# A change to a kernel

A Trainium2 kernel in Tile for eight cores. Each change is traced through the code before it is run; then its result is given, and at the end why.

## The inputs

From the reference program:

~~~python
D_MODEL = 1024
BATCH = 1
SEQ = 512
DEPTH = 1
GDN_HEADS = 8
GDN_HEAD_DIM = 128
GDN_WIDTH = GDN_HEADS * GDN_HEAD_DIM
CONV_WIDTH = 4
GDN_CHUNK = 64
FOX_HEADS = 16
FOX_HEAD_DIM = 64
FOX_WIDTH = FOX_HEADS * FOX_HEAD_DIM
FOX_BLOCK = 128
D_FF = -(-8 * D_MODEL // (3 * 256)) * 256
EPS = 1e-6
IN_SPLITS = (
    GDN_WIDTH, GDN_WIDTH, GDN_WIDTH,
    GDN_WIDTH,
    GDN_HEADS, GDN_HEADS,
    FOX_WIDTH, FOX_WIDTH, FOX_WIDTH,
    FOX_HEADS,
    FOX_WIDTH,
    D_MODEL, D_MODEL,
)
D_IN = sum(IN_SPLITS)
kernel_name = "hybrid_gdn_fox_gated_merge"
_drawn_inputs = setup_float32
def setup_float32(seed: int = 0) -> dict:
    key = jax.random.key(0)
    ks = jax.random.split(key, 20)
    f32 = jnp.float32
    def dense(k, fan_in, fan_out):
        return jax.random.normal(k, (DEPTH, fan_in, fan_out), f32) * fan_in ** -0.5
    def gain(k, n):
        return 1.0 + 0.02 * jax.random.normal(k, (DEPTH, n), f32)
    x = jax.random.normal(ks[0], (BATCH, SEQ, D_MODEL), f32)
    dt = jnp.exp(jax.random.uniform(ks[5], (DEPTH, GDN_HEADS), f32,
                                    minval=np.log(1e-3), maxval=np.log(1e-1)))
    return {
        "x": x,
        "norm_mix_w": gain(ks[1], D_MODEL),
        "w_in": dense(ks[2], D_MODEL, D_IN),
        "conv_w": jax.random.normal(ks[3], (DEPTH, CONV_WIDTH, 3 * GDN_WIDTH), f32) * CONV_WIDTH ** -0.5,
        "a_log": jnp.log(jax.random.uniform(ks[4], (DEPTH, GDN_HEADS), f32, minval=1.0, maxval=16.0)),
        "dt_bias": dt + jnp.log(-jnp.expm1(-dt)),
        "gdn_norm_w": gain(ks[6], GDN_HEAD_DIM),
        "fox_f_bias": jax.random.uniform(ks[7], (DEPTH, FOX_HEADS), f32, minval=1.0, maxval=4.0),
        "w_branch_a": dense(ks[8], GDN_WIDTH, D_MODEL),
        "w_branch_b": dense(ks[9], FOX_WIDTH, D_MODEL),
        "w_out": dense(ks[10], D_MODEL, D_MODEL),
        "norm_ffn_w": gain(ks[11], D_MODEL),
        "w_gate": dense(ks[12], D_MODEL, D_FF),
        "w_up": dense(ks[13], D_MODEL, D_FF),
        "w_down": dense(ks[14], D_FF, D_MODEL),
        "norm_final_w": 1.0 + 0.02 * jax.random.normal(ks[15], (D_MODEL,), f32),
    }
def setup_float32(seed=0):
    import zlib
    import numpy as np
    out = dict(_drawn_inputs(seed))
    spreads = {}
    factors = {'norm_mix_w': 4.354, 'gdn_norm_w': 8.0, 'norm_ffn_w': 13.378, 'norm_final_w': 8.189}
    for name, (base, spread) in spreads.items():
        noise = np.random.default_rng([zlib.crc32(name.encode()), seed]).standard_normal(out[name].shape)
        drawn = base * np.exp(spread * noise) if base else spread * noise
        out[name] = __import__('jax').numpy.asarray(drawn.astype(out[name].dtype))
    for name, factor in factors.items():
        out[name] = (out[name] * factor).astype(out[name].dtype)
    return out
def setup_inputs():
    return {k: jnp.asarray(v).astype(jnp.bfloat16) for k, v in setup_float32(0).items()}
~~~

## The kernel

This version passes the check below. Parts that the changes do not touch are left out, as marked.

~~~python
import numpy as np
import ml_dtypes
from concourse import mybir, bass
AF = mybir.ActivationFunctionType
OP = mybir.AluOpType
BF = mybir.dt.bfloat16
F32 = mybir.dt.float32
AX = ("core_a", "core_b", "hbm")
GRP = [list(range(8))]
def input_shard_spec():
    return {
        "w_gate": (None, None, AX),
# ... lines 13 to 18 left out
def _consts():
    i = np.arange(128)
    ident = np.eye(128)
    triu = (i[:, None] <= i[None, :]).astype(np.float32)
    sl = (i[:, None] > i[None, :]).astype(np.float32)
    cm = np.where(i[None, :] > i[:, None], -1e30, 0.0)
    masks = []
    for b in (1, 2, 4, 8, 16, 32, 64):
        j, c = i[:, None], i[None, :]
        m = (j // (2 * b) == c // (2 * b)) & ((c // b) % 2 == 1) & ((j // b) % 2 == 0)
        masks.append(m.astype(np.float32))
    big = np.stack([triu, sl, cm] + masks, 1).reshape(128, -1)
    return ident.astype(ml_dtypes.bfloat16), big.astype(ml_dtypes.bfloat16)
def kernel(tc, ins, outs):
# ... lines 33 to 36 left out
    V, A, PE, G = nc.vector, nc.scalar, nc.tensor, nc.gpsimd
# ... lines 38 to 41 left out
    def mm(o, l, r, start, stop, tr=False):
        return PE.matmul(o, l, r, start=start, stop=stop, skip_group_check=True, is_transpose=tr or None)
    def act(o, i, f, **k):
        return A.activation(o, i, f, **k)
    def table(name):
        A.preload_act_table_set(name)
    NLE, EXP = "natural_log_exp_and_others", "exp_and_others"
    ET = mybir.EngineType
    with tc.sbuf_pool(name="sb", bufs=1) as sb, tc.psum_pool(name="ps", bufs=1) as ps, \
            tc.manual_schedule(engines={ET.PE, ET.Activation, nc.vector.engine}):
        def T(shape, dt, name, tag=None, bufs=None):
            tag = tag or SHARE.get(name)
            if tag is None:
                return sb.tile(shape, dt, name=name)
            return sb.tile(shape, dt, name=name, tag=tag, bufs=bufs or 1)
        SHARE = {}
        for tag, names in (
# ... lines 59 to 61 left out
                ("cb0", "junk1"), ("cb1", "junk3"), ("kq", "junk0"), ("uw", "junk2"),
                ("L3", "fw10"), ("L4", "fw11"), ("L5", "rso0"), ("L6", "rso1"), ("xt3", "gu00 gu02 gu11"), ("th_k", "thz"), ("th_v", "tho"), ("egb", "sq_q"),
                ("L0", "gu01"), ("L1", "gu10"), ("L2", "gu12"),
                ("PT", "fall"), ("xn0", "HT0"), ("xn1", "HT1")):
            for n in [tag] + names.split():
                SHARE[n] = tag
# ... lines 68 to 74 stand in the diff
        V.memset(eps[:, 0:1], 1e-6)
        V.memset(eps[:, 1:2], 5.12e-10)
        ones = T([128, 128], BF, "ones")
        V.memset(ones[:], 1.0)
        ones1k = T([128, 128], BF, "ones1k")
# ... lines 80 to 87 stand in the diff
        V.memset(sgn[:], -1.0)
        V.memset(sgn[:, :, 0:1], 1.0)
        coef = T([128, 4], F32, "coef")
# ... lines 91 to 96 left out
        warm = P("tu", [128, 512])
        def keep_warm(n):
            for _ in range(n):
# ... lines 100 to 102 left out
        ident = T([128, 128], BF, "ident")
# ... lines 104 to 118 left out
        nc.sync.dma_start(out=ident[:], in_=t_id[:, :])
# ... lines 120 to 131 left out
        load_w("fk", 5136)
        load_w("v", 2048)
        load_w("q", 0)
        load_w("fq", 4112)
        load_w("z", 3072)
        load_w("fv", 6160)
        load_w("fo", 7200)
        load_w("ma", 8224)
        load_w("mb", 9248)
# ... lines 141 to 144 left out
        wa = T([128, 8, 1024], BF, "wa")
        wb = T([128, 8, 1024], BF, "wb")
        wo = T([128, 8, 1024], BF, "wo")
        for t, nm in ((wb, "w_branch_b"), (wa, "w_branch_a"), (wo, "w_out")):
# ... lines 149 to 156 left out
        for h in range(2):
            for t, nm in ((wg, "w_gate"), (wu, "w_up")):
                nc.sync.dma_start(out=t[:, 4 * h:4 * h + 4, 0:352],
                                  in_=ins[nm][0][512 * h:512 * h + 512, :].rearrange("(k p) c -> p k c", p=128))
# ... lines 161 to 163 left out
        TRIU, SL, CM = big[:, 0, :], big[:, 1, :], big[:, 2, :]
# ... lines 165 to 173 left out
        pcl = P("tu", [128, 40])
        mm(pcl[:, 0:8], nrow[0:8, :], ident[0:8, 0:8], True, True)
        V.tensor_copy(cols[:, 0:8], pcl[:, 0:8])
        def flat(t):
            return t[:].rearrange("p a b -> p (a b)")
        def bcol(c, k, n=128):
            return c.unsqueeze(2).to_broadcast([128, k, n])
        pkh = [P("y", [128, 2, 128]) for _ in range(2)]
# ... lines 182 to 185 left out
        def x_scale(i):
            junk = T([128, 1024], BF, f"junk{i}")
            act(junk[:], xt[i][:], AF.Square, accum_out=ssx[:, i:i + 1])
            act(lnx[:, i:i + 1], ssx[:, i:i + 1], AF.Ln, scale=1.0 / 1024, bias=eps[:, 0:1])
            act(rsx[:, i:i + 1], lnx[:, i:i + 1], AF.Exp, scale=-0.5)
        def x_diag(i):
            dg = T([128, 128], BF, f"dg{i}", "dg", 2)
            V.tensor_scalar(dg[:], ident[:], rsx[:, i:i + 1], None, OP.mult)
            dgs.append(dg)
        def x_tr(i):
            pts = [P("x" if i % 2 == 0 else "tu", [128, 4, 128]) for _ in range(2)]
# ... lines 197 to 200 left out
        def x_ev(i, pts, hh, on_act):
            if on_act:
                for k in range(4):
                    act(xnT[i][:, 4 * hh + k, :], pts[hh][:, k, :], AF.Copy, scale=nmw[:, 4 * hh + k:4 * hh + k + 1])
            else:
                V.tensor_tensor(xnT[i][:, 4 * hh:4 * hh + 4, :], pts[hh][:], bcol(nmw[:, 4 * hh:4 * hh + 4], 4), OP.mult)
        pads = {}
        for name in ("k", "v", "q"):
            pads[name] = T([128, 3 + 512], BF, "pad_" + name)
            V.memset(pads[name][:, 0:3], 0.0)
# ... lines 211 to 216 stand in the diff
        x_scale(0)
        x_diag(0)
        p0 = x_tr(0)
# ... lines 220 to 226 left out
        pcl2 = P("tu", [128, 40])
        mm(pcl2[:, 8:20], cwr[0:12, :], ident[0:12, 0:12], True, True)
        mm(pcl2[:, 20:37], nfr[0:17, :], ident[0:17, 0:17], False, True)
        act(coef[:, 0:1], alog[:], AF.Exp)
# ... lines 231 to 241 left out
        A.copy(pads["k"][:, 3:259], flat(pkh[0]))
# ... lines 243 to 247 left out
        pg = P("tu", [128, 4, 4])
        k_tile(2)
        for i in range(3):
            g_tile(i)
        diag = T([128, 12, 128], BF, "diag")
# ... lines 253 to 262 stand in the diff
        G.tensor_scalar(hgw[:], gnw, 0.5, None, OP.mult)
        hnfw = T([128, 8], F32, "hnfw")
        G.tensor_scalar(hnfw[:], nfw, 0.5, None, OP.mult)
        fq = [T([128, 512], BF, f"fq{h}") for h in range(2)]
        G.memset(fq[0][64:128, :], 0.0)
        G.memset(fq[1][0:64, :], 0.0)
        VV = [T([128, 4, 128], BF, f"V{h}") for h in range(2)]
        G.memset(VV[0][:, :, 64:128], 0.0)
        G.memset(VV[1][:, :, 0:64], 0.0)
        cqq = T([128, 128], BF, "cqq")
        G.memset(cqq[:], 1.28e-4)
        def proj_chunks(name, p, swap=False):
            for i in range(4):
                for k in range(8):
                    l, r = (xnT[i][:, k, :], ws[name][:, k, :]) if swap else (ws[name][:, k, :], xnT[i][:, k, :])
                    mm(p[:, i, :], l, r, i == 0 and k == 0, k == 7)
# ... lines 279 to 297 stand in the diff
        ecol = T([128, 3, 4], F32, "ecol")
        sk = T([128, 4], F32, "sk")
        r2 = T([128, 4], F32, "r2")
        nbr2 = T([128, 4], F32, "nbr2")
        rk = T([128, 4], F32, "rk")
# ... lines 303 to 305 left out
        def gates():
# ... lines 307 to 309 left out
            V.tensor_tensor(zt[:], pg[:], bias4[:].unsqueeze(1).to_broadcast([128, 4, 4]), OP.add)
            V.scalar_tensor_tensor(flat(na), flat(zt), -1.0, flat(zt), OP.mult, OP.min)
            act(na[:], na[:], AF.Exp)
            act(na[:], na[:], AF.Ln, bias=1.0)
            V.tensor_tensor(zt[:], zt[:], sgn[:], OP.mult)
            V.scalar_tensor_tensor(flat(zt), flat(zt), 0.0, flat(na), OP.max, OP.add)
# ... lines 316 to 321 stand in the diff
            sqk = T([128, 4, 128], BF, "sqk")
            c2["k"] = k2
            th = T([128, 512], BF, "th_k")
            pad = pads["k"]
            V.tensor_copy(pad[:, 259:515], flat(pkh[1]))
            gates()
            pcs = []
            def kconv(h):
                pc = P("tu", [128, 2, 128])
                for j in range(4):
                    mm(flat(pc), diag[:, 4 + j, :], pad[:, 256 * h + j:256 * h + j + 256], j == 0, j == 3)
                pcs.append(pc)
            kconv(0)
            yield 0.3
            kconv(1)
# ... lines 337 to 349 stand in the diff
            for h in range(2):
# ... lines 351 to 359 stand in the diff
            yield 1.2
            pG = P("tu", [128, 4, 128])
            pss = P("y", [128, 4])
            for n in range(4):
                mm(pss[:, n:n + 1], sqk[:, n, :], ones[:, 0:1], n == 0, True)
            for n in range(4):
                mm(pG[:, n, :], k2[:, n, :], k2[:, n, :], n == 0, True)
            V.tensor_scalar(sk[:], pss[:], 4e-6, None, OP.add)
            V.reciprocal(r2[:], sk[:])
            V.scalar_tensor_tensor(nbr2[:], r2[:], -1.0, beta[:], OP.mult, OP.mult)
            G.tensor_tensor(rk[:], sk[:], half4[:], OP.pow)
            yield 0.6
            L = [None] + [T([128, 4, 128], BF, f"L{lv}") for lv in range(1, 7)]
            TUs = [[T([128, 4, 128], BF, f"tu{g}_{i}") for i in range(2)] for g in range(2)]
            idb = ident[:].unsqueeze(1).to_broadcast([128, 2, 128])
            for g in range(2):
# ... lines 376 to 378 left out
                U1 = TUs[g][0][:, 2:4, :]
                V.tensor_tensor(U1, lt[:, gs, :], MASK[0].unsqueeze(1).to_broadcast([128, 2, 128]), OP.mult)
# ... lines 381 to 397 stand in the diff
                def ystage(g):
                    cur = TUs[g][(lv - 1) % 2]
                    pY = P("y", [128, 2, 128])
                    for c in range(2):
                        mm(pY[:, c, :], L[lv][:, 2 * g + c, :], cur[:, c, :], c == 0, True)
                    Y = T([128, 2, 128], BF, f"Y{lv}_{g}", f"Y{g}", 2)
                    (V.tensor_copy if g == 0 else A.copy)(Y[:], pY[:])
# ... lines 405 to 417 stand in the diff
                        yield FILL
            Uf.extend(TUs[n // 2][0][:, 2 + n % 2, :] for n in range(4))
        FILL = 0.5
        hrinv = T([128, 4], F32, "hrinv")
        br = T([128, 4], F32, "br")
        esr = T([128, 4], F32, "esr")
        egb = T([128, 4, 128], BF, "egb")
        qe = T([128, 4, 128], BF, "qe")
        vk = T([128, 4, 2, 128], BF, "vk")
        kq = T([128, 4, 2, 128], BF, "kq")
# ... lines 428 to 552 stand in the diff
                pu = P("tu", [128, 2, 128])
                mm(pu[:], Uf[n0 + c], vk[:, n0 + c, :, :], True, True)
                if c == 0:
                    V.tensor_scalar(uw[:, n0, :, :], pu[:], br[:, n0:n0 + 1], None, OP.mult)
                else:
                    act(uw[:, n0 + 1, :, :], pu[:], AF.Copy, scale=br[:, n0 + 1:n0 + 2])
            yield 0.5
        def gdn_tail_a(half):
            n0 = 2 * half
            pS = P("tu", [128, 2, 128])
            poa = P("tu", [128, 2, 128])
            if half == 0:
                pac = P("tu", [128, 2, 128])
                mm(pS[:, 0, :], kq[:, 0, 0, :], uw[:, 0, 0, :], True, True)
                mm(pac[:], uw[:, 1, 1, :], kq[:, 1, :, :], True, True)
                A.copy(S[1][:], pS[:, 0, :])
                V.scalar_tensor_tensor(at[:, 1, :], ident[:], ecol[:, 2, 1:2], pac[:, 0, :], OP.mult, OP.subtract)
                V.tensor_tensor(ct[:, 1, :], qe[:, 1, :], pac[:, 1, :], OP.subtract)
                mm(poa[:, 0, :], uw[:, 0, 0, :], kq[:, 0, 1, :], True, True)
                mm(poa[:, 1, :], uw[:, 1, 0, :], kq[:, 1, 1, :], False, False)
                mm(pS[:, 1, :], kq[:, 1, 0, :], uw[:, 1, 0, :], False, False)
                yield 0.6
                mm(pS[:, 1, :], at[:, 1, :], S[1][:], False, True)
                A.copy(S[2][:], pS[:, 1, :])
# ... lines 577 to 583 stand in the diff
                V.tensor_tensor(ct[:, 2, :], qe[:, 2, :], pac[:, 1, :], OP.subtract)
                V.tensor_tensor(ct[:, 3, :], qe[:, 3, :], pac3[:], OP.subtract)
                mm(poa[:, 0, :], uw[:, 2, 0, :], kq[:, 2, 1, :], True, False)
                mm(poa[:, 1, :], uw[:, 3, 0, :], kq[:, 3, 1, :], False, False)
                mm(pS[:, 0, :], kq[:, 2, 0, :], uw[:, 2, 0, :], True, False)
                yield 0.6
                mm(pS[:, 0, :], at[:, 2, :], S[2][:], False, True)
                A.copy(S[3][:], pS[:, 0, :])
                mm(poa[:, 0, :], S[2][:], ct[:, 2, :], False, True)
                yield 0.5
                mm(poa[:, 1, :], S[3][:], ct[:, 3, :], False, True)
            lo = 256 * half
            sq_o = T([128, 256], BF, f"sq_o{half}")
            act(sq_o[:], flat(poa), AF.Square)
            og = T([128, 256], BF, f"og{half}")
            V.scalar_tensor_tensor(og[:], flat(poa), hgw[:], zz[:, lo:lo + 256], OP.mult, OP.mult)
            tails[half] = sq_o, og
            yield 0.6
        tails = {}
        def gdn_tail_b(half):
            lo = 256 * half
            sq_o, og = tails[half]
            prs = P("tu", [128, 256])
            mm(prs[:], cqq[:], sq_q[:, lo:lo + 256], True, False)
            mm(prs[:], ones128[:], sq_o[:], False, True)
            rso = T([128, 256], F32, f"rso{half}")
# ... lines 610 to 616 stand in the diff
            while gens:
                for g in list(gens):
                    try:
                        next(g)
                    except StopIteration:
                        gens.remove(g)
        def seq(*gens):
            for g in gens:
                yield from g
        def par(*gens):
            gens = list(gens)
            while gens:
                for g in list(gens):
                    try:
                        yield next(g)
                    except StopIteration:
                        gens.remove(g)
        def weave(main, fill):
            for t in main:
                while t > 0:
                    c = next(fill, None)
# ... lines 638 to 645 stand in the diff
        def bcast(cc, i, dst, src, kind):
            kw = {"rearrange": "R p S f -> S p R f"} if kind == "a2a" else {"repeat": "R p f -> S p R f"}
            inc = cc.remote_dma_broadcast_einops(dst, src, remote_sem=cc.sems[i], **kw)
            cc.wait_inc(cc.sems[i], inc, acquire=[dst])
        def ymm(p, W_, r, start):
            for mt in range(8):
                for k in range(8):
# ... lines 653 to 660 stand in the diff
                mm(php[:, mt, :], xm[:, mt * 128:mt * 128 + 128], id2[:, 32 * half:32 * half + 32], mt == 0, False)
# ... lines 662 to 671 stand in the diff
                for k in range(8):
                    mm(php[:, mt, :], wo[:, k, mt * 128:mt * 128 + 128], y2[:, k, :], False, k == 7)
                if mt % 2:
                    yield 0.4
            h1w = T([128, 8, 32], BF, f"h1w{half}")
            V.tensor_tensor(h1w[:], php[:], bcol(hnfw[:], 8, 32), OP.mult)
            bcast(cc, s0, HT[half][:], flat(h1w), "ag")
            sqh = T([128, 8, 32], BF, f"sqh{half}")
            act(sqh[:], php[:], AF.Square, scale=0.5)
            act(h1[half][:], php[:], AF.Copy, scale=0.5)
            yield 0.6
            prh = P("y", [128, 32])
            for mt in range(8):
                mm(prh[:], ones1k[:], sqh[:, mt, :], mt == 0, mt == 7)
            rh = T([128, 32], F32, f"rh{half}")
            act(rh[:], prh[:], AF.Ln, bias=eps[:, 0:1])
            act(rh[:], rh[:], AF.Exp, scale=-0.5)
            bcast(cc, s1, rb[half][:], rh[:], "ag")
# ... lines 690 to 696 stand in the diff
                    if k == 3:
                        yield 0.5
# ... lines 699 to 701 left out
            V.tensor_tensor(gu[:], p[:], flat(rb[half]).unsqueeze(1).to_broadcast([128, 2, 256]), OP.mult)
            tg = T([128, 256], BF, f"tg{half}{f}", "tg", 2)
            act(tg[:], gu[:, 0, :], AF.Tanh, scale=0.5)
# ... lines 705 to 707 left out
            V.scalar_tensor_tensor(af[:], tg[:], 1.0, pr[:], OP.add, OP.mult)
# ... lines 709 to 714 left out
        def down(half, cc, s0):
            for j in range(2):
                dn = T([128, 8, 4, 32], BF, f"dn{half}{j}")
                for qq in range(2):
# ... lines 719 to 727 left out
                    else:
                        act(o, i, AF.Copy, scale=0.5)
                    yield 0.8
                bcast(cc, s0 + j, rd[half][j][:], dn[:].rearrange("p s q t -> p s (q t)"), "a2a")
        def final(half, cc, s0):
            fn = P("y", [128, 2, 4, 32])
            for j in range(2):
                mm(fn[:, j, :, :], ident[:], h1[half][:].rearrange("p (q j) f -> p j q f", j=2)[:, j, :, :], j == 0, False)
            for j in range(2):
                for R in range(8):
                    mm(fn[:, j, :, :], ident[:], rd[half][j][:, R, :], False, R == 7)
# ... lines 739 to 750 left out
            act(rf[:], prf[:], AF.Ln, bias=eps[:, 0:1])
            act(rf[:], rf[:], AF.Exp, scale=-0.5)
# ... lines 753 to 756 left out
            for j in range(2):
                mm(pf[:, j, :], fw[:, j, :, :].rearrange("p q t -> p (q t)"), ident[:], True, True, tr=True)
            fo_ = T([128, 2, 128], BF, f"fo_{half}")
            V.tensor_copy(fo_[:], pf[:])
            bcast(cc, s0, fall[half], flat(fo_), "ag")
            o = out[256 * half:256 * half + 256, :].rearrange("(r t) (q f) -> q t r f", t=32, q=4)
            for q in range(4):
# ... lines 764 to 790 stand in the diff
            drain(seq(ffn_f(0, 0), ffn_f(0, 1), ffn_f(0, 2)))
            f10 = ffn_f(1, 0)
            weave(down(0, cc, 0), f10)
            drain(seq(f10, ffn_f(1, 1), ffn_f(1, 2)))
            table(NLE)
            fl = final(0, cc, 4)
            next(fl)
            next(fl)
            d1 = down(1, cc, 2)
            drain(par(d1, fl))
            drain(final(1, cc, 5))
~~~

## The check

Each version is built for the chip and then run in the instruction-level simulator with its race detector on. The run must end, and the outputs must be finite and agree with the reference within bounds. A version can fail by a data race, a semaphore race, a deadlock, NaN or inf, wrong values, a read of memory that it has not written, or a refusal by the build. The simulator fills memory that was never written with NaN and refuses most reads of bytes that still belong to an earlier tile. Tile gives a tile its slot at its first write; tiles of one tag take their slots in the order in which the code first writes them, while other ready work may be reordered; a deadlock over slots is found when the kernel is built.

## Change 1, to the kernel above

~~~diff
--- before.py
+++ after.py
@@ -68,7 +68,7 @@
         _n = [0]
         def P(tag, shape, dt=F32):
             _n[0] += 1
-            return ps.tile(shape, dt, name=f"{tag}{_n[0]}", tag=tag, bufs={"tu": 4, "y": 2, "x": 2}[tag])
+            return ps.tile(shape, dt, name=f"{tag}{_n[0]}", tag=tag, bufs={"tu": 3, "y": 2, "x": 3}[tag])
         zero = T([128, 512], BF, "zero")
         V.memset(zero[:], 0.0)
         eps = T([128, 2], F32, "eps")
@@ -80,8 +80,6 @@
         V.memset(ones1k[:], 1.0 / 1024)
         ones128 = T([128, 128], BF, "ones128")
         V.memset(ones128[:], 1.0 / 128)
-        onesf = T([128, 128], F32, "onesf")
-        V.memset(onesf[:], 1.0)
         half4 = T([128, 4], F32, "half4")
         V.memset(half4[:], -0.5)
         sgn = T([128, 4, 4], F32, "sgn")
@@ -211,6 +209,7 @@
         gt = T([128, 4, 4], F32, "gt")
         beta = T([128, 4], F32, "beta")
         gtri = T([128, 4, 128], BF, "gtri")
+        ghl = T([128, 2, 4, 4], BF, "ghl")
         def g_tile(i):
             for k in range(8):
                 mm(pg[:, i, :], xnT[i][:, k, :], w4[:, k, :], i == 0 and k == 0, k == 7)
@@ -253,10 +252,6 @@
         for c in (1, 2, 0):
             G.tensor_tensor(diag[:, 4 * c:4 * c + 4, :], ident[:].unsqueeze(1).to_broadcast([128, 4, 128]),
                             bcol(cwc[:, 4 * c:4 * c + 4], 4), OP.mult)
-        triuf = T([128, 128], F32, "triuf")
-        G.tensor_copy(triuf[:], TRIU)
-        slf = T([128, 128], F32, "slf")
-        G.tensor_copy(slf[:], SL)
         id2 = T([128, 128], BF, "id2")
         G.tensor_scalar(id2[:], ident[:], 2.0, None, OP.mult)
         hgw = T([128, 1], F32, "hgw")
@@ -279,19 +274,6 @@
                 if i < 3:
                     yield 0.55
         c2 = {}
-        def conv(s, name, p, tag):
-            pad = pads[name]
-            A.copy(pad[:, 3:], flat(p))
-            yield 0.5
-            pc = P(tag, [128, 512])
-            for j in range(4):
-                mm(pc[:], diag[:, s * 4 + j, :], pad[:, j:j + 512], j == 0, j == 3)
-            th = T([128, 512], BF, "th_" + name)
-            act(th[:], pc[:], AF.Tanh, scale=0.5)
-            o = T([128, 4, 128], BF, "c2_" + name)
-            V.scalar_tensor_tensor(flat(o), th[:], 1.0, pc[:], OP.add, OP.mult)
-            c2[name] = o
-            yield 1.0
         cb = [T([128, 512], F32, f"cb{h}") for h in range(2)]
         cdram = tc.dram_tile([8, 128], F32, name="cdram")
         dT = T([128, 4, 128], BF, "dT")
@@ -316,6 +298,8 @@
             V.tensor_tensor(gt[:], zt[:], coef[:].unsqueeze(1).to_broadcast([128, 4, 4]), OP.mult)
             table(EXP)
             act(beta[:], gt[:, :, 1], AF.Exp)
+            G.tensor_copy(ghl[:, 0, :, :], gt[:].rearrange("p n j -> p j n"))
+            G.tensor_tensor(ghl[:, 1, :, :], gt[:].rearrange("p n j -> p j n"), ghl[:, 0, :, :], OP.subtract)
             V.tensor_tensor(gtri[:], TRIU.unsqueeze(1).to_broadcast([128, 4, 128]), bcol(gt[:, :, 0], 4), OP.mult)
         def gdn():
             k2 = T([128, 4, 128], BF, "c2_k")
@@ -337,13 +321,7 @@
             yield 0.6
             pd = P("tu", [128, 4, 128])
             mm(pd[:], SL, gtri[:], True, True)
-            pcol = P("tu", [128, 5, 4])
-            mm(pcol[:, 0, :], triuf[:], gt[:, :, 0], True, True)
-            mm(pcol[:, 1, :], slf[:], gt[:, :, 0], False, True)
-            mm(pcol[:, 2, :], onesf[:], gt[:, :, 0], False, True)
-            mm(pcol[:, 3:5, :].rearrange("p a (b c) -> p (a b) c", c=2), triuf[:], gt[:, :, 2:4], False, False)
-            for s in (1, 2, 3):
-                mm(pcol[:, 3:5, :].rearrange("p a (b c) -> p (a b) c", c=2)[:, s:4, :], onesf[:], gt[:, 0:4 - s, 2:4], False, s == 3)
+            yield 0.4
             for h in range(2):
                 act(th[:, 256 * h:256 * h + 256], flat(pcs[h]), AF.Tanh, scale=0.5)
             act(dT[:], pd[:], AF.Exp)
@@ -351,9 +329,18 @@
                 sl = slice(256 * h, 256 * h + 256)
                 V.scalar_tensor_tensor(flat(k2)[:, sl], th[:, sl], 1.0, flat(pcs[h]), OP.add, OP.mult)
                 V.tensor_tensor(flat(sqk)[:, sl], flat(k2)[:, sl], flat(k2)[:, sl], OP.mult)
+            pcol = P("y", [128, 5, 4])
+            for i in range(2):
+                g0, gf = ghl[:, i, 0, :], ghl[:, i, 2:4, :]
+                mm(pcol[:, 0, :], TRIU, g0, i == 0, i == 1)
+                mm(pcol[:, 1, :], SL, g0, False, i == 1)
+                mm(pcol[:, 2, :], ones[:], g0, False, i == 1)
+                mm(pcol[:, 3:5, :], TRIU, gf, False, False)
+                for s in (1, 2, 3):
+                    mm(pcol[:, 3:5, s:4], ones[:], gf[:, :, 0:4 - s], False, i == 1 and s == 3)
             act(ecol[:], pcol[:, 0:3, :], AF.Exp)
             negc = T([128, 8], F32, "negc")
-            act(negc[:].rearrange("p (h n) -> p n h", h=2), pcol[:, 3:5, :].rearrange("p a (b c) -> p (a b) c", c=2), AF.Copy, scale=-1.0)
+            act(negc[:].rearrange("p (h n) -> p h n", h=2), pcol[:, 3:5, :], AF.Copy, scale=-1.0)
             nc.gpsimd.dma_start(out=cdram[:].rearrange("m p -> p m"), in_=negc[:], allow_slow_non_contiguous=True)
             for h in range(2):
                 nc.gpsimd.dma_start(out=cb[h][:], in_=cdram[4 * h:4 * h + 4, :].rearrange("(o m) p -> o (m p)", o=1).partition_broadcast(128))
@@ -381,17 +368,16 @@
                 V.tensor_tensor(U1, U1, idb, OP.add)
                 for lv in (1, 2):
                     V.tensor_tensor(L[lv][:, gs, :], lt[:, gs, :], MASK[lv].unsqueeze(1).to_broadcast([128, 2, 128]), OP.mult)
-                yield 0.8
+            yield 2.2
             for lv in range(3, 7):
                 G.tensor_tensor(L[lv][:], lt[:], MASK[lv].unsqueeze(1).to_broadcast([128, 4, 128]), OP.mult)
-            Tb = [P("tu", [128, 2, 128]) for _ in range(2)]
-            Ub = [P("tu", [128, 2, 128]) for _ in range(2)]
+            TU = [P("tu", [128, 4, 128]) for _ in range(2)]
             for g in range(2):
                 for c in range(2):
-                    mm(Tb[g][:, c, :], TUs[g][0][:, 2 + c, :], ident[:], c == 0, False)
-                mm(Ub[g][:], ident[:], TUs[g][0][:, 2:4, :], True, False)
-                (A.copy if g == 0 else V.tensor_copy)(TUs[g][0][:, 0:2, :], Tb[g][:])
-                yield 0.3
+                    mm(TU[g][:, c, :], TUs[g][0][:, 2 + c, :], ident[:], c == 0, False)
+                mm(TU[g][:, 2:4, :], ident[:], TUs[g][0][:, 2:4, :], False, False)
+                (A.copy if g == 0 else V.tensor_copy)(TUs[g][0][:, 0:2, :], TU[g][:, 0:2, :])
+                yield FILL
             for lv in range(1, 7):
                 last = lv == 6
                 Ys = [None, None]
@@ -405,13 +391,12 @@
                     Ys[g] = Y
                 def tstage(g):
                     cur, nxt, Y = TUs[g][(lv - 1) % 2], TUs[g][lv % 2], Ys[g]
-                    if not last:
-                        for c in range(2):
-                            mm(Tb[g][:, c, :], cur[:, 2 + c, :], Y[:, c, :], False, True)
-                        A.copy(nxt[:, 0:2, :], Tb[g][:])
                     for c in range(2):
-                        mm(Ub[g][:, c, :], Y[:, c, :], cur[:, 2 + c, :], False, True)
-                    V.tensor_copy(nxt[:, 2:4, :], Ub[g][:])
+                        if not last:
+                            mm(TU[g][:, c, :], cur[:, 2 + c, :], Y[:, c, :], False, True)
+                        mm(TU[g][:, 2 + c, :], Y[:, c, :], cur[:, 2 + c, :], False, True)
+                    o = 2 if last else 0
+                    (A.copy if g == 0 else V.tensor_copy)(nxt[:, o:4, :], TU[g][:, o:4, :])
                 for st in (ystage, tstage):
                     for g in range(2):
                         st(g)
@@ -428,125 +413,160 @@
         dTm = T([128, 4, 128], BF, "dTm")
         sq_q = T([128, 512], BF, "sq_q")
         zz = T([128, 512], BF, "zz")
-        def vq(s, name):
-            p = P("x", [128, 4, 128])
-            yield from proj_chunks(name, p)
-            yield from conv(s, name, p, "x")
-        def prep():
-            k2, v2, q2 = c2["k"], c2["v"], c2["q"]
+        live = {}
+        def proj(name, swap=False):
+            def g():
+                p = live[name] = P("x", [128, 4, 128])
+                yield from proj_chunks(name, p, swap)
+                yield 0.55
+            return g
+        def pad_ev(name):
+            return lambda: A.copy(pads[name][:, 3:], flat(live[name]))
+        def conv(s, name):
+            def g():
+                pc = live["c" + name] = P("x", [128, 512])
+                for j in range(4):
+                    mm(pc[:], diag[:, s * 4 + j, :], pads[name][:, j:j + 512], j == 0, j == 3)
+                yield 1.05
+            return g
+        def conv_ev(name):
+            def f():
+                pc = live["c" + name]
+                th = T([128, 512], BF, "th_" + name)
+                act(th[:], pc[:], AF.Tanh, scale=0.5)
+                o = c2[name] = T([128, 4, 128], BF, "c2_" + name)
+                V.scalar_tensor_tensor(flat(o), th[:], 1.0, pc[:], OP.add, OP.mult)
+            return f
+        def trans(nm):
+            def g():
+                p = live["t" + nm] = P("x", [128, 4, 128], BF)
+                for n in range(4):
+                    mm(p[:, n, :], c2[nm][:, n, :], ident[:], True, True, tr=True)
+                yield 0.27
+            return g
+        def pk_ev():
             V.scalar_tensor_tensor(hrinv[:], sk[:], 0.5, rk[:], OP.mult, OP.mult)
             V.tensor_tensor(br[:], beta[:], rk[:], OP.mult)
             V.tensor_tensor(esr[:], ecol[:, 1, :], rk[:], OP.mult)
             G.tensor_tensor(dTm[:], dT[:], TRIU.unsqueeze(1).to_broadcast([128, 4, 128]), OP.mult)
-            pk_ = P("x", [128, 4, 128], BF)
+            V.tensor_tensor(vk[:, :, 1, :], live["tk"][:], bcol(ecol[:, 0, :], 4), OP.mult)
+            V.tensor_tensor(kq[:, :, 0, :], live["tk"][:], bcol(esr[:], 4), OP.mult)
+        def pv_ev():
             for n in range(4):
-                mm(pk_[:, n, :], k2[:, n, :], ident[:], True, True, tr=True)
-            V.tensor_tensor(vk[:, :, 1, :], pk_[:], bcol(ecol[:, 0, :], 4), OP.mult)
-            yield 0.3
-            pv_ = P("x", [128, 4, 128], BF)
+                act(vk[:, n, 0, :], live["tv"][:, n, :], AF.Copy, scale=hrinv[:, n:n + 1])
+        def pe():
+            p = live["e"] = P("x", [128, 4, 128])
+            mm(p[:], ones[:], gtri[:], True, True)
+            yield 0.27
+        def pe_ev():
+            act(egb[:], live["e"][:], AF.Exp)
+            G.tensor_tensor(qe[:], c2["q"][:], egb[:], OP.mult)
+            G.tensor_tensor(sq_q[:], flat(c2["q"]), flat(c2["q"]), OP.mult)
+        def pqk():
+            p = live["qk"] = P("x", [128, 4, 128])
             for n in range(4):
-                mm(pv_[:, n, :], v2[:, n, :], ident[:], True, True, tr=True)
-            V.tensor_tensor(kq[:, :, 0, :], pk_[:], bcol(esr[:], 4), OP.mult)
+                mm(p[:, n, :], c2["k"][:, n, :], c2["q"][:, n, :], n == 0, True)
+            yield 0.27
+        def pqk_ev():
             for n in range(4):
-                act(vk[:, n, 0, :], pv_[:, n, :], AF.Copy, scale=hrinv[:, n:n + 1])
-            yield 0.3
-            pe_ = P("x", [128, 4, 128])
-            mm(pe_[:], ones[:], gtri[:], True, True)
-            act(egb[:], pe_[:], AF.Exp)
-            yield 0.3
-            pqk = P("x", [128, 4, 128])
-            for n in range(4):
-                mm(pqk[:, n, :], k2[:, n, :], q2[:, n, :], n == 0, True)
-            for n in range(4):
-                V.scalar_tensor_tensor(kq[:, n, 1, :], pqk[:, n, :], rk[:, n:n + 1], dTm[:, n, :], OP.mult, OP.mult)
-            G.tensor_tensor(qe[:], q2[:], egb[:], OP.mult)
-            G.tensor_tensor(sq_q[:], flat(q2), flat(q2), OP.mult)
-            yield 0.3
+                V.scalar_tensor_tensor(kq[:, n, 1, :], live["qk"][:, n, :], rk[:, n:n + 1], dTm[:, n, :], OP.mult, OP.mult)
         fkT = T([128, 512], BF, "fkT")
-        def p_fk():
-            p = P("x", [128, 4, 128])
-            yield from proj_chunks("fk", p)
-            A.copy(fkT[:], flat(p))
-            yield 0.55
-        def p_fq():
-            p = P("x", [128, 4, 128])
-            yield from proj_chunks("fq", p)
+        def fk_ev():
+            A.copy(fkT[:], flat(live["fk"]))
+        def fq_ev():
+            p = live["fq"]
             act(fq[0][0:64, :], flat(p)[0:64], AF.Copy, scale=0.125)
             act(fq[1][64:128, :], flat(p)[64:128], AF.Copy, scale=0.125)
-            yield 0.55
-        def p_fv():
-            p = P("x", [128, 4, 128])
-            yield from proj_chunks("fv", p, True)
+        def fv_ev():
+            p = live["fv"]
             for h in range(2):
                 A.copy(VV[h][:, :, 64 * h:64 * h + 64], p[:, :, 64 * h:64 * h + 64])
-            yield 0.55
-        def p_z():
-            p = P("x", [128, 4, 128])
-            yield from proj_chunks("z", p)
+        def z_ev():
+            p = live["z"]
             thz = T([128, 512], BF, "thz")
             act(thz[:], flat(p), AF.Tanh, scale=0.5)
             V.scalar_tensor_tensor(zz[:], thz[:], 1.0, flat(p), OP.add, OP.mult)
-            yield 0.55
-        tho = T([128, 512], BF, "tho")
-        def p_fo():
-            p = P("x", [128, 4, 128])
-            yield from proj_chunks("fo", p)
-            act(tho[:], flat(p), AF.Tanh, scale=0.5)
-            yield 0.55
-        pk1 = [T([128, 8, 3, 32], BF, f"pk1{h}") for h in range(2)]
-        def p_mg(j, nm):
-            p = P("x", [128, 4, 128])
-            yield from proj_chunks(nm, p)
-            for h in range(2):
-                act(pk1[h][:, :, 1 + j, :], flat(p)[:, 256 * h:256 * h + 256].rearrange("p (s f) -> p s f", s=8), AF.Tanh, scale=0.5)
-            yield 0.55
+        def fo_ev():
+            tho = live["tho"] = T([128, 512], BF, "tho")
+            act(tho[:], flat(live["fo"]), AF.Tanh, scale=0.5)
+        pkb = T([128, 8, 64], BF, "pkb")
+        pka = [T([128, 8, 3, 32], BF, f"pka{h}") for h in range(2)]
+        def mg_ev(j, nm):
+            def f():
+                p = flat(live[nm])
+                for h in range(2):
+                    act(pka[h][:, :, 1 + j, :], p[:, 256 * h:256 * h + 256].rearrange("p (s f) -> p s f", s=8), AF.Tanh, scale=0.5)
+            return f
+        def pipe(items):
+            pend = None
+            for it in items:
+                g, ev = it if isinstance(it, tuple) else (it, None)
+                first = True
+                for c in g():
+                    yield c
+                    if first and pend:
+                        pend()
+                        pend = None
+                    first = False
+                pend = ev
+            if pend:
+                pend()
         nmx = T([128, 2, 4], F32, "nmx")
         sm = T([128, 2, 4], F32, "sm")
         rsm = T([128, 2, 4], F32, "rsm")
         PT = T([128, 2, 4, 512], BF, "PT")
-        def fox_tile(n):
+        pms = {}
+        def fS(n):
             W = 128 * (n + 1)
-            if W <= 256:
-                st = P("x", [128, 2, 256])
-                ss = [st[:, 0, :], st[:, 1, :]]
-            pms = []
-            for h in range(2):
-                s = ss[h] if W <= 256 else P("x", [128, 512])[:]
-                mm(s[:, 0:W], fq[h][:, n * 128:n * 128 + 128], fkT[:, 0:W], h == 0 or W > 256, False)
-                mm(s[:, n * 128:W], ident[:], CM, False, True)
-                so = T([128, 512], F32, f"so{h}{n}", "so", 2)
-                V.tensor_tensor_reduce(so[:, 0:W], s[:, 0:W], cb[h][:, 0:W], -1.0, 1e30, OP.add, OP.min, accum_out=nmx[:, h, n:n + 1])
-                Pm = T([128, 512], BF, f"P{h}{n}", "Pm", 3)
-                act(Pm[:, 0:W], so[:, 0:W], AF.Exp, scale=-1.0, bias=nmx[:, h, n:n + 1], accum_out=sm[:, h, n:n + 1])
-                pms.append(Pm)
-                yield 0.3 + 0.068 * n
-            for h in range(2):
-                V.reciprocal(rsm[:, h, n:n + 1], sm[:, h, n:n + 1])
-                V.tensor_scalar(pms[h][:, 0:W], pms[h][:, 0:W], rsm[:, h, n:n + 1], 0.5, OP.mult, OP.mult)
-            yield 0.4
-            pp = P("x", [128, 2, 4, 128], BF)
-            for h in range(2):
-                for m in range(n + 1):
-                    mm(pp[:, h, m, :], pms[h][:, m * 128:m * 128 + 128], ident[:], True, True, tr=True)
-            (A.copy if n != 1 else V.tensor_copy)(PT[:, :, 0:n + 1, n * 128:n * 128 + 128], pp[:, :, 0:n + 1, :])
-            yield 0.5
-        def fox(half):
-            yield from fox_tile(2 * half)
-            yield from fox_tile(2 * half + 1)
-            pob = P("x", [128, 256])
+            def g():
+                if W <= 256:
+                    st = P("x", [128, 2, 256])
+                for h in range(2):
+                    s = st[:, h, :] if W <= 256 else P("x", [128, 512])[:]
+                    live["s", h] = s
+                    mm(s[:, 0:W], fq[h][:, n * 128:n * 128 + 128], fkT[:, 0:W], h == 0 or W > 256, False)
+                    mm(s[:, n * 128:W], ident[:], CM, False, True)
+                yield 0.3 + 0.135 * n
+            def ev():
+                for h in range(2):
+                    s = live["s", h]
+                    so = T([128, 512], F32, f"so{h}{n}", "so", 2)
+                    V.tensor_tensor_reduce(so[:, 0:W], s[:, 0:W], cb[h][:, 0:W], -1.0, 1e30, OP.add, OP.min, accum_out=nmx[:, h, n:n + 1])
+                    Pm = pms[h] = T([128, 512], BF, f"P{h}{n}", "Pm", 3)
+                    act(Pm[:, 0:W], so[:, 0:W], AF.Exp, scale=-1.0, bias=nmx[:, h, n:n + 1], accum_out=sm[:, h, n:n + 1])
+                for h in range(2):
+                    V.reciprocal(rsm[:, h, n:n + 1], sm[:, h, n:n + 1])
+                    V.tensor_scalar(pms[h][:, 0:W], pms[h][:, 0:W], rsm[:, h, n:n + 1], 0.5, OP.mult, OP.mult)
+            return g, ev
+        def fP(n):
+            W = 128 * (n + 1)
+            def g():
+                pp = live["pp"] = P("x", [128, 2, 4, 128], BF)
+                for h in range(2):
+                    for m in range(n + 1):
+                        mm(pp[:, h, m, :], pms[h][:, m * 128:m * 128 + 128], ident[:], True, True, tr=True)
+                yield 0.14 * (n + 1)
+            def ev():
+                A.copy(PT[:, :, 0:n + 1, n * 128:n * 128 + 128], live["pp"][:, :, 0:n + 1, :])
+            return g, ev
+        def fV(half):
             q0 = 256 * half
-            todo = [(h, m) for m in range(2 * half + 2) for h in range(2)]
-            for i, (h, m) in enumerate(todo):
-                lo = max(q0, 128 * m)
-                mm(pob[:, lo - q0:256], VV[h][:, m, :], PT[:, h, m, lo:q0 + 256], i == 0, i == len(todo) - 1)
-            V.scalar_tensor_tensor(pk1[half][:, :, 0, :], tho[:, q0:q0 + 256].rearrange("p (s f) -> p s f", s=8), 1.0,
-                                   pob[:].rearrange("p (s f) -> p s f", s=8), OP.add, OP.mult)
-            yield 0.5
+            def g():
+                pob = live["pob"] = P("x", [128, 256])
+                todo = [(h, m) for m in range(2 * half + 2) for h in range(2)]
+                for i, (h, m) in enumerate(todo):
+                    lo = max(q0, 128 * m)
+                    mm(pob[:, lo - q0:256], VV[h][:, m, :], PT[:, h, m, lo:q0 + 256], i == 0, i == len(todo) - 1)
+                yield 0.4 + 0.4 * half
+            def ev():
+                V.scalar_tensor_tensor(pkb[:, :, 32 * half:32 * half + 32], live["tho"][:, q0:q0 + 256].rearrange("p (s f) -> p s f", s=8), 1.0,
+                                       live["pob"][:].rearrange("p (s f) -> p s f", s=8), OP.add, OP.mult)
+            return g, ev
         uw = T([128, 4, 2, 128], BF, "uw")
         at = T([128, 4, 128], BF, "at")
         ct = T([128, 4, 128], BF, "ct")
         S = [None] + [T([128, 128], BF, f"S{i}") for i in (1, 2, 3)]
-        oa = [T([128, 8, 32], BF, f"oa{h}") for h in range(2)]
+        oa = [pka[h][:, :, 0, :] for h in range(2)]
         def gdn_uw(half):
             n0 = 2 * half
             for c in range(2):
@@ -577,7 +597,7 @@
                 mm(poa[:, 1, :], S[1][:], ct[:, 1, :], False, True)
             else:
                 pac = P("tu", [128, 2, 128])
-                pac3 = P("tu", [128, 128])
+                pac3 = P("y", [128, 128])
                 mm(pac[:], uw[:, 2, 1, :], kq[:, 2, :, :], True, True)
                 mm(pac3[:], uw[:, 3, 1, :], kq[:, 3, 1, :], True, True)
                 V.scalar_tensor_tensor(at[:, 2, :], ident[:], ecol[:, 2, 2:3], pac[:, 0, :], OP.mult, OP.subtract)
@@ -610,7 +630,7 @@
             act(rso[:], prs[:], AF.Ln, bias=eps[:, 1:2])
             rsb = T([128, 256], BF, f"rsb{half}")
             act(rsb[:], rso[:], AF.Exp, scale=-0.5)
-            V.tensor_tensor(flat(oa[half]), og[:], rsb[:], OP.mult)
+            V.tensor_tensor(oa[half], og[:].rearrange("p (s f) -> p s f", s=8), rsb[:].rearrange("p (s f) -> p s f", s=8), OP.mult)
             yield 0.3
         def drain(*gens):
             gens = list(gens)
@@ -638,8 +658,8 @@
                     if c is None:
                         break
                     t -= c
-        e1 = [T([128, 8, 3, 32], BF, f"e1{h}") for h in range(2)]
-        ea = [T([128, 8, 32], BF, f"ea{h}") for h in range(2)]
+        eb = T([128, 8, 64], BF, "eb")
+        ea = [T([128, 8, 3, 32], BF, f"ea{h}") for h in range(2)]
         HT = [T([128, 8, 256], BF, f"HT{h}") for h in range(2)]
         rb = [T([128, 8, 32], F32, f"rb{h}") for h in range(2)]
         h1 = [T([128, 8, 32], BF, f"h1{h}") for h in range(2)]
@@ -653,8 +673,12 @@
                     mm(p[:, mt, :], W_[:, k, mt * 128:mt * 128 + 128], r(k), start and mt == 0 and k == 0, k == 7)
                 if mt % 2:
                     yield 0.4
+        pyb_ = []
+        def yb_phase():
+            pyb = P("x", [128, 8, 64])
+            pyb_.append(pyb)
+            yield from ymm(pyb, wb, lambda k: eb[:, k, :], True)
         def yphase(half, cc, s0, s1):
-            pyb = P("tu", [128, 8, 32])
             pya = P("tu", [128, 8, 32])
             php = P("tu", [128, 8, 32])
             for mt in range(8):
@@ -662,10 +686,9 @@
             yb2 = T([128, 8, 32], BF, f"yb2{half}")
             ya2 = T([128, 8, 32], BF, f"ya2{half}")
             y2 = T([128, 8, 32], BF, f"y2{half}")
-            yield from ymm(pyb, wb, lambda k: e1[half][:, k, 0, :], True)
-            V.scalar_tensor_tensor(yb2[:], e1[half][:, :, 2, :], 1.0, pyb[:], OP.add, OP.mult)
-            yield from ymm(pya, wa, lambda k: ea[half][:, k, :], True)
-            V.scalar_tensor_tensor(ya2[:], e1[half][:, :, 1, :], 1.0, pya[:], OP.add, OP.mult)
+            yield from ymm(pya, wa, lambda k: ea[half][:, k, 0, :], True)
+            V.scalar_tensor_tensor(yb2[:], ea[half][:, :, 2, :], 1.0, pyb_[0][:, :, 32 * half:32 * half + 32], OP.add, OP.mult)
+            V.scalar_tensor_tensor(ya2[:], ea[half][:, :, 1, :], 1.0, pya[:], OP.add, OP.mult)
             V.tensor_tensor(y2[:], ya2[:], yb2[:], OP.add)
             yield 0.8
             for mt in range(8):
@@ -690,7 +713,7 @@
             yield 0.4
         aT = {}
         def ffn_f(half, f):
-            p = P("tu", [128, 2, 256])
+            p = P(("tu", "x")[f % 2], [128, 2, 256])
             for j, W_ in enumerate((wg, wu)):
                 for k in range(8):
                     mm(p[:, j, :], W_[:, k, f * 128:f * 128 + 128], HT[half][:, :, k * 32:k * 32 + 32], j == 0 and k == 0, k == 7)
@@ -764,27 +787,23 @@
                 nc.sync.dma_start(out=o[q], in_=fall[half][32 * q:32 * q + 32, :, :])
             yield 0.1
         k_tile(3)
-        main = gdn()
-        fill = seq(p_fk(), vq(2, "v"), vq(0, "q"), prep(), p_fq(), p_z(), p_fv(), par(fox(0), seq(p_fo(), p_mg(0, "ma"), p_mg(1, "mb"))))
-        weave(main, fill)
-        weave(gdn_uw(0), fill)
-        weave(gdn_uw(1), fill)
-        with tc.collective(replica_groups=GRP, sems=8,
-                           shared_outs=[t[:].rearrange("p a b c -> p (a b c)") if len(t.shape) == 4 else t[:] for t in e1 + ea + HT + rb]) as cc:
-            weave(gdn_tail_a(0), fill)
-            drain(fill)
-            bcast(cc, 0, e1[0][:].rearrange("p r j f -> p r (j f)"), pk1[0][:].rearrange("p r j f -> p r (j f)"), "a2a")
+        fill = pipe([(proj("fk"), fk_ev), (proj("v"), pad_ev("v")), (proj("q"), pad_ev("q")), (conv(2, "v"), conv_ev("v")),
+                     (proj("fq"), fq_ev), (conv(0, "q"), conv_ev("q")), (trans("k"), pk_ev), (trans("v"), pv_ev),
+                     fS(0), (proj("fv", True), fv_ev), fP(0), fS(1), (proj("fo"), fo_ev), fP(1), fS(2), (pe, pe_ev), fV(0), (pqk, pqk_ev),
+                     (proj("z"), z_ev), fP(2), fS(3), (proj("ma"), mg_ev(0, "ma")), fP(3),
+                     (proj("mb"), mg_ev(1, "mb")), fV(1)])
+        weave(seq(gdn(), gdn_uw(0), gdn_uw(1), gdn_tail_a(0), gdn_tail_a(1)), fill)
+        drain(fill)
+        with tc.collective(replica_groups=GRP, sems=7,
+                           shared_outs=[eb[:]] + [t[:].rearrange("p a b c -> p a (b c)") for t in ea] + [t[:] for t in HT + rb]) as cc:
+            bcast(cc, 0, eb[:], pkb[:], "a2a")
             table(NLE)
-            drain(gdn_tail_b(0))
-            bcast(cc, 1, ea[0][:], oa[0][:], "a2a")
-            f1 = fox(1)
-            weave(seq(gdn_tail_a(1), gdn_tail_b(1)), f1)
-            y0 = yphase(0, cc, 4, 5)
-            weave(f1, y0)
-            bcast(cc, 2, e1[1][:].rearrange("p r j f -> p r (j f)"), pk1[1][:].rearrange("p r j f -> p r (j f)"), "a2a")
-            bcast(cc, 3, ea[1][:], oa[1][:], "a2a")
-            drain(y0)
-            drain(yphase(1, cc, 6, 7))
+            for h in range(2):
+                drain(gdn_tail_b(h))
+                bcast(cc, 1 + h, ea[h][:].rearrange("p r j f -> p r (j f)"), pka[h][:].rearrange("p r j f -> p r (j f)"), "a2a")
+            drain(yb_phase())
+            drain(yphase(0, cc, 3, 4))
+            drain(yphase(1, cc, 5, 6))
         table(EXP)
         with tc.collective(replica_groups=GRP, sems=6,
                            shared_outs=[t[:] for t in rd[0] + rd[1]] + fall) as cc:
~~~

### Trace

1. The diff, hunk by hunk.
 - `P`: PSUM slots become `tu` 3, `y` 2, `x` 3.
 - `onesf`, `triuf`, `slf` removed; `ghl` [128,2,4,4] BF added.
 - Old `conv` removed.
 - `gates`: two GpSimd writes of `ghl`.
 - `gdn`: `pcol` moves to tag `y`, bf16 operands, layout (j, n); `negc` view changes; a `yield 0.4` is added.
 - `Tb`/`Ub` (four `tu`) become `TU` (two `tu`, T in 0:2, U in 2:4).
 - Fill generators become (g, ev) pairs under `pipe`, with the `live` dict.
 - `pk1`/`oa` become `pkb`/`pka`; `e1`/`ea` become `eb`/`ea`.
 - `pac3` to `y`; `oa` is a view of `pka`.
 - `pyb` is made once for both halves in `x`; `ffn_f` alternates `tu`/`x`.
 - Driver: one `weave`; the collective starts after the fill, with 7 semaphores.

2. Banks: 3+2+3 = 8, each tile at most one bank. `pyb` is 8*64 fp32 = 2048 bytes; `pp` is 1024 bf16 = 2048 bytes. This fits exactly.

3. `tu` with three slots, in emission order. `kconv(0)`, `kconv(1)` and `pd` make three. `pg` is read by `gates()` before the first of them. `pG` then follows the reads of `pcs` and `pd`. `pG` plus two `TU` is three. `gdn_uw` holds one `pu` at a time. `gdn_tail_a(0)` holds `pS`, `poa`, `pac`: three. In half 1, `pac3` is in `y`, so three again, after `sq_o` and `og` of half 0 were emitted. `yphase` holds `pya`, `php`. The order of emission is a valid sequential order for these slots, so no cycle arises here.

4. The prologue also uses `tu`: `warm`, `pcl`, `pcl2`, two `pts` for odd i, `pg`. Could four be live there? `pcl` is copied at once. Whether `warm`, the two `pts` and `pcl2` overlap depends on lines 220 to 247, which are partly left out. This stays a residual risk. The tags in `down` and part of `final` are also left out.

5. `y`: `pkh` is evacuated before `kconv`. `pcol` then `pss` are two, and `pcol` is read by `ecol` and `negc` before `pss` is written. `pY` follows one per group. `pac3` comes after the last `pY`. This closes.

6. `x` under `pipe`. An ev is emitted when the generator resumes after the first chunk of the next item, so normally two tiles are live. The worst place is `fS(2)`: `pp` of `fP(1)` plus two score tiles is three; then `fP(1)`'s ev is emitted, and `pe` makes the third beside the two scores. `fS(3)` after `fP(2)` is the same. Three slots suffice, where two would not.

7. Does any fill item read something not yet emitted? Chunks are numbered: fk 1-4, v 5-8, q 9-12, conv v 13, fq 14-17, conv q 18, trans k 19, trans v 20, fS0 21, fv 22-25, fP0 26, fS1 27, fo 28-31, fP1 32, fS2 33, pe 34, fV0 35, pqk 36, z 37-40, fP2 41, fS3 42, ma 43-46, fP3 47, mb 48-51, fV1 52.
 Budgets: 0.3 takes chunk 1; 0.6 to 3; 0.4 to 4, then `k2` and `negc` are emitted; 1.2 to 7, then `sk`, `rk`; 0.6 to 9; 2.2 to 13 (3*0.55 + 1.05). `trans("k")` at 19 and `pk_ev` at request 21 come after `k2`, `ecol` and `rk`. `fS(0)`'s ev at request 22 follows the `cb` DMA.

8. The reverse: does `main` read what the fill has not yet written? The two initial FILLs take 14, 15. The 24 level FILLs of 0.5 go 16, 17, 18, 20, 22, 23, 24, 25, 27, 28, 29, 30, 31, 33, 35, 37, 38, 39, 40, 42, 43, 44, 45, 46. `gdn_uw` needs `vk` and `br` (`pk_ev` at 21, `pv_ev` at 22): written. `gdn_tail_a(0)` needs `qe` (`pe_ev` at request 36), `kq[:, :, 1]` (`pqk_ev` at 38) and `zz` (`z_ev` at 42): all emitted by the twentieth FILL. It closes with about four FILLs to spare; further unseen yields would only add margin.

9. Inside the pipe: `pad_ev("v")` at request 10 precedes `conv` v at 13; `pad_ev("q")` at request 14 precedes 18. `pms` of `fS(n)` is filled before `fP(n)` and overwritten only by the later `fS`. `fP(1)`'s copy into `PT` comes at request 34, before `fV(0)` at 35. `fP(3)`'s copy comes after `mb`'s first chunk, before `fV(1)`. `tho` is written at request 33, before `fV(0)`'s ev. Keys in `live` (`v`, `cv`, `tv`) do not collide. Tag sharing: `th_v` is last read in `conv_ev("v")`, before `tho`; `egb` is read by `qe` before `sq_q` is first written. `Pm` with three slots: `P1` of tile n+1 takes the slot of `P0` of n, whose reads in `fP(n)` are already emitted.

10. `TU` accumulation. `mm(TU[g][:, c, :], ..., c == 0, False)` clears the bank once; the c=1 and U writes find clear bits and overwrite. The Trainium skill (PSUM page) says a first matmul clears the whole 2 KiB bank on the written quadrants, and groups in disjoint columns may follow without it. All later writes have start False, so T and U accumulate in their own columns. At `lv` = 6, `o` = 2 and T is neither updated nor copied; `nxt` is `TUs[g][0]`, which `Uf` reads at `2 + n % 2`. Would a copy reading the bank collide with PE writing it? T, U and the copy are one tile; Tile serializes same-bank accesses of two engines within a tile.

11. `pcol`: only `i == 0` on column group 0 starts; the others overwrite once, then i=1 adds the low parts. `ghl[:, i, j, n]` comes from `gt[n, j]`, so j=0 is the decay and 2:4 the two forget gates. `TRIU` on block n plus `ones` on `gf[:, :, 0:4 - s]` into `s:4` gives the prefix over blocks: s=3 adds block 0 to block 3. High plus low bf16 keeps about 16 bits. `TRIU`, `SL`, `ones` are 0/1, exact in bf16. `negc` as (h, n) matches (j, n), and the `cdram` order stays `4*h`. The GpSimd operands are SBUF only, so the PSUM ban is not met.

12. Exchange. `pkb[:, s, 32*half + f]` holds fox of token 256*half+32s+f; `eb[:, k, :]` feeds `wb` with 64 columns, and `yphase` takes `32 * half`. `pka` slots: 0 is `oa`, 1 is `ma`, 2 is `mb`; `ya2` uses 1 and `yb2` uses 2, as the old pairing did. Writers of `pka`: slots 1 and 2 during the fill, slot 0 in `gdn_tail_b`, all before its broadcast. The shared views are `p a (b c)` = [128,8,96], the same shape the broadcasts use.

13. Semaphores: 0; 1, 2; 3, 4; 5, 6. That is seven, each with one broadcast and one wait, so no increment can meet another wait. `HT0` shares with `xn0`; the last projection is drained before the collective begins.

14. Activation tables: tanh and exp run under `EXP` throughout the fill; `Ln` in `gdn_tail_b` and `yphase` follows `table(NLE)`. Copy and square ran in both regimes, and the Trainium skill (ScalarE page) lists cheap functions as filler in every set.

15. SBUF: 3*512 bytes are removed and 64 added; `pkb`+`pka` equal 4096 as did `pk1`+`oa`, and `eb`+`ea` equal `e1`+`ea`. There is no growth unless a left-out share line named the old tiles.

16. Weighing: the riskiest new access is the read of `zz` in `gdn_tail_a(0)`, closed by `z_ev` at request 42 within the levels. Residual doubt is a `tu` slot cycle in the left-out prologue. Nothing printed fails, so the forecast is a pass, with a deadlock next.

Verdict before the run: it passes the check (chance of passing: 77 in 100).

### Result

The version passed the check.

## Why change 1 passed

A near version read memory that it had not written, or went out of bounds:

~~~text
concourse.bass_interp.WorkerFailure: Worker process crashed during simulation: 1 (exit code 1), 2 (exit code 1), 3 (exit code 1), 4 (exit code 1), 5 (exit code 1), 6 (exit code 1), 7 (exit code 1), 8 (exit code 1)
Worker 1 raised RuntimeError: Attempt to read data for sbuf tensor tho_430 (id: 93) accessed memory that's potentially conflicting with
- th_v_698 (line 56, id: 137)
(The other workers' errors are in this exception's
~~~

From that version to this one:

~~~diff
--- before.py
+++ after.py
@@ -487,6 +487,6 @@
             act(thz[:], flat(p), AF.Tanh, scale=0.5)
             V.scalar_tensor_tensor(zz[:], thz[:], 1.0, flat(p), OP.add, OP.mult)
-        tho = T([128, 512], BF, "tho")
         def fo_ev():
+            tho = live["tho"] = T([128, 512], BF, "tho")
             act(tho[:], flat(live["fo"]), AF.Tanh, scale=0.5)
         pkb = T([128, 8, 64], BF, "pkb")
@@ -560,5 +560,5 @@
                 yield 0.4 + 0.4 * half
             def ev():
-                V.scalar_tensor_tensor(pkb[:, :, 32 * half:32 * half + 32], tho[:, q0:q0 + 256].rearrange("p (s f) -> p s f", s=8), 1.0,
+                V.scalar_tensor_tensor(pkb[:, :, 32 * half:32 * half + 32], live["tho"][:, q0:q0 + 256].rearrange("p (s f) -> p s f", s=8), 1.0,
                                        live["pob"][:].rearrange("p (s f) -> p s f", s=8), OP.add, OP.mult)
             return g, ev
@@ -790,6 +790,6 @@
         fill = pipe([(proj("fk"), fk_ev), (proj("v"), pad_ev("v")), (proj("q"), pad_ev("q")), (conv(2, "v"), conv_ev("v")),
                      (proj("fq"), fq_ev), (conv(0, "q"), conv_ev("q")), (trans("k"), pk_ev), (trans("v"), pv_ev),
-                     fS(0), (proj("fv", True), fv_ev), fP(0), fS(1), (proj("z"), z_ev), fP(1), fS(2), (pe, pe_ev), (pqk, pqk_ev), fV(0),
-                     (proj("fo"), fo_ev), fP(2), fS(3), (proj("ma"), mg_ev(0, "ma")), fP(3),
+                     fS(0), (proj("fv", True), fv_ev), fP(0), fS(1), (proj("fo"), fo_ev), fP(1), fS(2), (pe, pe_ev), fV(0), (pqk, pqk_ev),
+                     (proj("z"), z_ev), fP(2), fS(3), (proj("ma"), mg_ev(0, "ma")), fP(3),
                      (proj("mb"), mg_ev(1, "mb")), fV(1)])
         weave(seq(gdn(), gdn_uw(0), gdn_uw(1), gdn_tail_a(0), gdn_tail_a(1)), fill)
~~~

The easiest place to break was the shared slot of `tho` and `th_v`. `SHARE` gives them one tag, and `T` uses `bufs or 1`, so they have one slot. `conv_ev("v")` writes `th_v`, later `fo_ev` writes `tho`, and `fV(half)`'s `ev` reads it.

The list order keeps this right: `(proj("fo"), fo_ev), fP(1), fS(2), (pe, pe_ev), fV(0), (pqk, pqk_ev)`. `pipe` calls an `ev` when the next item resumes after its first chunk. So `fo_ev` is emitted at request 33 and `fV(0)`'s read at request 37. By then `th_v`'s last read, in `conv_ev("v")` at request 15, is long emitted.

The near version listed `fV(0),` and then `(proj("fo"), fo_ev)`. Its first read of `tho` came before any write of it, while the slot held `th_v`; the message names that pair, `tho_430` and `th_v_698`. Slots go to first writes (stated with the check), so the early `T(..., "tho")` gave it no bytes. Creating `tho` inside `fo_ev` also puts the call beside its first write; that edit alone was not run.

The kernel before the change also called `T` early. There `par(fox(0), seq(p_fo(), ...))` emitted `act(tho[:], ...)` within `p_fo`'s first four turns, and `fox(0)` read it after eight yields.

On a chip. No chip run of this version is shown, and a pass in the simulator leaves that open.

The trace in hindsight. The forecast was right. Step 9 decided it: "`tho` is written at request 33, before `fV(0)`'s ev" holds, as that `ev` is emitted at request 37. The closing step named `zz` as the riskiest access instead; its count holds too (`z_ev` at request 42, the twentieth of 24 level FILLs).

Step 7 is false in "`fS(0)`'s ev at request 22": `fS(0)` is chunk 21 and `fv` begins with 22, so it is emitted at request 23. The conclusion stands, as `cb` is loaded after chunk 4.

Steps 4 and 16 left a `tu` cycle in the unprinted prologue open; the pass settles that it builds. Steps 4 and 15 leaned on left-out lines for tags and shares.

To carry over. When fill work is reordered in a deferred-evacuation pipeline, place every `ev` at the request where it is really emitted, and check that each tile on a one-slot shared tag is written there before its first read and after the previous tile's last read.
